# A change to a kernel

A Trainium2 kernel in raw Bass. Each change is traced through the code before it is run; then its result is given, and at the end why.

## The inputs

From the reference program:

~~~python
D_MODEL = 1024
BATCH = 1
SEQ = 256
DEPTH = 2
CHUNK = 64
SSM_WIDTH = D_MODEL // 4
SSM_GROUP = 16
SSM_GROUPS = SSM_WIDTH // SSM_GROUP
SSM_STATE = 64
GMLP_WIDTH = D_MODEL // 4
GMLP_HEADS = 4
GMLP_HEAD_DIM = GMLP_WIDTH // GMLP_HEADS
GMLP_WINDOW = 128
DIFF_WIDTH = D_MODEL // 2
DIFF_HEADS = 4
DIFF_VDIM = DIFF_WIDTH // DIFF_HEADS
DIFF_QK_DIM = DIFF_VDIM // 2
MIX_WIDTH = SSM_WIDTH + GMLP_WIDTH + DIFF_WIDTH
IN_COLS = SSM_WIDTH + 2 * GMLP_WIDTH + 3 * DIFF_WIDTH
D_FF = ((8 * D_MODEL // 3 + 127) // 128) * 128
CONV_WIDTH = 3
ROPE_THETA = 10000.0
Q_BLOCK = 128
EPS = 1e-6
DEPTH_2 = 1
HEAD_DIM = 64
BRANCH_WIDTH = D_MODEL // 2
A_GROUPS = ((128, 1), (512, 4), (2048, 16))
A_HEADS = BRANCH_WIDTH // HEAD_DIM
B_HEADS = BRANCH_WIDTH // HEAD_DIM
B_KV_HEADS = B_HEADS // 4
M_HEADS = 4
M_HEAD_DIM = BRANCH_WIDTH // M_HEADS
N_MEM = 256
GRID_W = 64
NORM_EPS = 1e-6
NEG_INF = -1e30
N_BRANCHES = 3
A_QKV = 3 * len(A_GROUPS) * A_HEADS * HEAD_DIM
def setup_inputs(seed=0):
    out = dict(first_inputs(seed))
    for name, value in second_inputs(seed + 1).items():
        if name != "x":
            out[name + "_2"] = value
    return out
def setup_inputs(seed=0):
    import zlib
    import numpy as np
    out = dict(_drawn_inputs(seed))
    spreads = {}
    factors = {'ssm_a_re': 64.0,
     'ssm_a_im': 22.256,
     'ssm_log_dt': 25.032,
     'ssm_b_re': 30.064,
     'ssm_b_im': 31.32,
     'ssm_c_re': 30.632,
     'ssm_c_im': 32.224,
     'ssm_b_glu': 46.296,
     'gmlp_v_g': 5.421,
     'gmlp_b_s': 4.666,
     'q_norm_g': 4.05,
     'k_norm_g': 4.53,
     'lambda_k1': 8.0,
     'subln_g': 3.681,
     'ffn_norm_g': 2.832,
     'b_merge_2': 14.395,
     'q_norm_2': 40.289,
     'k_norm_2': 58.074,
     'g_mem_2': 22.798,
     'conv_b': 2.998,
     'g_pre_2': 3.488,
     'w_br_a_2': 8.0,
     'g_post_2': 8.0}
    for name, (base, spread) in spreads.items():
        noise = np.random.default_rng([zlib.crc32(name.encode()), seed]).standard_normal(out[name].shape)
        drawn = base * np.exp(spread * noise) if base else spread * noise
        out[name] = __import__('jax').numpy.asarray(drawn.astype(out[name].dtype))
    for name, factor in factors.items():
        out[name] = (out[name] * factor).astype(out[name].dtype)
    return out
~~~

## The kernel

This version passes the check below. Parts that the changes do not touch are left out, as marked.

~~~python
from contextlib import ExitStack
import math
import numpy as np
import concourse.bass as bass
from concourse import mybir
P = 128
TOK, TT = 256, 2
D, KD = 1024, 8
LAYERS = 2
GROUPS, GCH, STATE = 16, 16, 64
ST = GROUPS * STATE // P
QKD, VD, DH = 64, 128, 4
# ... lines 13 to 22 left out
LAMBDA_INIT = [0.8 - 0.6 * math.exp(-0.3 * l) for l in range(LAYERS)]
CHUNKS = [("km", 8, 512), ("vm", 8, 512)]
for _l in range(LAYERS):
# ... lines 26 to 47 left out
for _l in range(LAYERS):
# ... lines 49 to 63 left out
for _n in range(NG):
    EMPTIED[f"av{_n}"] = [("av_ready", 2 * _n + 2)]
# ... lines 66 to 77 left out
COL, NCOL = spans(("are", 16), ("aim", 16), ("ldt", 16), ("gattn", 16), ("gffn", 16), ("dskip", 4),
                  ("bglu", 4), ("bs", 8), ("gpre", 8), ("gmem", 8), ("conv", LAYERS * 2 * FT * 4))
# ... lines 80 to 83 left out
def build(nc, weights, x, mem, cols, rows, lams, bmerge, consts, amask, bexp, cexp, wst, wglu, out, upto=99):
    with ExitStack() as ctx:
# ... lines 86 to 88 left out
        def sem(name):
            if name not in sems:
                sems[name] = ctx.enter_context(nc.semaphore(name))
            return sems[name]
# ... lines 93 to 95 left out
        xres = sbt(ctx, "xres", [P, TT, D])
        xn = sbt(ctx, "xn", [P, TT, D])
# ... lines 98 to 109 left out
        gss = sbt(ctx, "gss", [P, LAYERS, TT])
        gr = sbt(ctx, "gr", [P, LAYERS, TT])
# ... lines 112 to 115 left out
        nlam = sbt(ctx, "nlam", [P, LAYERS])
# ... lines 117 to 127 left out
        def wide(ap, n, dim=1):
            a = ap.unsqueeze(dim)
            shape = list(a.shape)
            shape[dim] = n
            return a.to_broadcast(shape)
# ... lines 133 to 135 left out
        cex = sbt(one, "cex", [P, 2, ST, 32])
        sp_ = sbt(one, "sp_", [P, 24, 16])
# ... lines 138 to 140 left out
        tab = sbt(one, "tab", [P, 2, ST, TOK])
        wglus = sbt(one, "wglus", [P, 2, 256])
        wsts = sbt(one, "wsts", [P, 4, P])
        pw = sbt(one, "pw", [P, 5, ST])
        ta = sbt(one, "ta", [P, 2, ST, 16])
        tb = sbt(one, "tb", [P, 2, ST, 16])
        tq = sbt(one, "tq", [P, 2, ST, 8])
        mix = ExitStack()
        one.enter_context(mix)
        bu = sbt(mix, "bu", [P, ST, 2, TOK])
# ... lines 151 to 206 left out
        NORM_GAIN = [("gmem", 0), ("gattn", 0), ("gffn", 0), ("gattn", 8), ("gffn", 8), ("gpre", 0)]
        def md_vn(h):
            return xn[:, :, 768 + h * 64:768 + (h + 1) * 64]
        def md_g(k):
            return md[:, 0, k, :]
        def merge_tanh(act, i):
            act.wait_ge(sem("gate_sum"), 2 * i + 2)
            act.activation(gt[:, :, 512 * i:512 * i + 512], gt[:, :, 512 * i:512 * i + 512], ACT.Tanh,
                           scale=0.5).then_inc(sem("gate_ready"), 1)
        def gate_sum(dve, i):
            nm = f"mg{i}"
            dve.wait_ge(pair_used, end_pair(nm))
            dve.wait_ge(sem(f"brow_landed{i % 2}"), 16 * (i // 2 + 1))
# ... lines 220 to 255 stand in the diff
            re, im = cex[:, 0, :, :], cex[:, 1, :, :]
            for o, (i_, k) in enumerate(((re, cr), (im, nci), (re, nci), (im, ncr))):
                link(eng.tensor_tensor(cf[:, o, :, :], i_, k, ALU.mult))
            eng.tensor_tensor(re, cf[:, 0, :, :], cf[:, 1, :, :], ALU.add).then_inc(sem("cex_ready"), 1)
            eng.tensor_tensor(im, cf[:, 2, :, :], cf[:, 3, :, :], ALU.add).then_inc(sem("cex_ready"), 1)
        @block.sync
# ... lines 262 to 275 stand in the diff
                    small(bex[:], bexp[0], "bex_landed")
                    small(cex[:], cexp[0], "cex_landed")
                    small(wsts[:], wst[0], "wst_landed")
                    small(wglus[:], wglu[0], "wglu_landed")
                if p == FIRST[chunk("up0_0")] + 6:
                    for s in ("y_done", "glu_done", "sgu_done"):
                        sp.wait_ge(sem(s), 1)
                    small(bex[:], bexp[1], "bex_landed")
                    small(cex[:], cexp[1], "cex_landed")
                    small(wsts[:], wst[1], "wst_landed")
                    small(wglus[:], wglu[1], "wglu_landed")
                if p == FIRST[chunk("gb")]:
                    sp.wait_ge(pair_used, end_pair("down1_1"))
                    small(ma[:], amask, "ma_landed")
                for i in range(6):
                    if p == (FIRST[chunk("mg1")] + 3 if i < 2 else FIRST[chunk(f"mg{i}")] + 2):
# ... lines 292 to 295 left out
                        small(brow[:, i % 2, :], bmerge[:, 512 * i:512 * i + 512].to_broadcast([P, 512]), f"brow_landed{i % 2}")
                if p + 1 == NPAIRS or (upto == 1 and p + 1 == FIRST[chunk("mq")]):
                    break
            if upto == 1:
                sp.wait_ge(sem("resid"), 4 * 2 * LAYERS)
                sp.dma_start(out.rearrange("(t p) d -> p t d", p=P), xres[:]).then_inc(sem("out_stored"), 16)
# ... lines 302 to 304 left out
            small(gpost[:], bmerge[:, 3 * D:4 * D].to_broadcast([P, D]), "gpost_landed")
            for t in range(TT):
                sp.wait_ge(sem("y_ready"), t + 1)
                sp.dma_start(out[t * P:(t + 1) * P, :], xn[:, t, :]).then_inc(sem("out_stored"), 16)
            sp.wait_ge(sem("out_stored"), 32)
        POOL_POST = (5, 7)
        def post_rotate(eng, l, s, products):
            mine = [x for x in range(ST) if (x in POOL_POST) == (s in POOL_POST)]
            name = "state_ready_pool" if s in POOL_POST else "state_ready"
            before = len(mine) * l + mine.index(s)
            if before:
                eng.wait_ge(sem(name), 2 * before)
            cc, ss = wide(tab[:, 0, s, :], 2), wide(tab[:, 1, s, :], 2)
            eng.tensor_tensor(products[:, 0, :, :], bu[:, s, :, :], cc, ALU.mult).then_inc(sem(name + "_p"), 1)
            eng.tensor_tensor(products[:, 1, :, :], bu[:, s, :, :], ss, ALU.mult).then_inc(sem(name + "_p"), 1)
            eng.wait_ge(sem(name + "_p"), 2 * before + 2)
            eng.tensor_tensor(bu[:, s, 0, :], products[:, 0, 0, :], products[:, 1, 1, :], ALU.subtract).then_inc(sem(name), 1)
            eng.tensor_tensor(bu[:, s, 1, :], products[:, 0, 1, :], products[:, 1, 0, :], ALU.add).then_inc(sem(name), 1)
# ... lines 323 to 332 left out
        def _(pe):
# ... lines 334 to 370 left out
            def norm_transposes(n):
# ... lines 372 to 377 left out
                for t in range(TT):
                    pe.wait_ge(sem("xn_ready"), 2 * n + t + 1)
                    for f in range(KD):
                        o = AUX[f // 2][:, (f % 2) * TOK + t * P:(f % 2) * TOK + (t + 1) * P]
                        m = pe.transpose(o, xn[:, t, f * P:(f + 1) * P], ident)
# ... lines 383 to 392 left out
            for l in range(LAYERS):
# ... lines 394 to 400 left out
                for s in range(ST):
                    if s >= 4:
                        pe.wait_ge(sem("bu_ready"), ST * l + s - 3)
# ... lines 404 to 410 left out
                def head_transposes(which, banks, n):
                    pe.wait_ge(sem("bu_ready"), ST * (l + 1))
                    pe.wait_ge(sem("rope_ready"), 4 * (2 * l + which + 1))
                    for h in range(DH):
                        for t in range(TT):
                            o = banks[h // 2][:, (h % 2) * TOK + t * P:(h % 2) * TOK + (t + 1) * P]
                            m = pe.transpose(o, xn[:, t, which * 512 + h * P:which * 512 + (h + 1) * P], ident)
# ... lines 418 to 472 left out
                pe.wait_ge(sem("cex_ready"), 2 * (l + 1))
                for ct in range(2):
                    for j in range(4):
                        s = 4 * ct + j
                        mine = [x for x in range(ST) if (x in POOL_POST) == (s in POOL_POST)]
                        pe.wait_ge(sem("state_ready_pool" if s in POOL_POST else "state_ready"), 2 * (len(mine) * l + mine.index(s) + 1))
                        for c in range(2):
                            m = pe.matmul(T1[32 * j:32 * j + 32, ct * TOK:(ct + 1) * TOK], cex[:, c, s, :], bu[:, s, c, :],
# ... lines 481 to 483 left out
                for f in range(2):
                    for t in range(TT):
                        m = pe.transpose(S0[:, f * TOK + t * P:f * TOK + (t + 1) * P], xn[:, t, 512 + f * P:512 + (f + 1) * P], ident)
                m.then_inc(sem("mix_tr"), 1)
                pe.wait_ge(sem("diff_ready"), 2 * (l + 1))
                for f in range(4):
                    for t in range(TT):
                        bank = (S1, T0)[f // 2]
                        m = pe.transpose(bank[:, (f % 2) * TOK + t * P:(f % 2) * TOK + (t + 1) * P],
                                         xn[:, t, f * P:(f + 1) * P], ident)
# ... lines 494 to 525 left out
            for f in range(2):
                for t in range(TT):
                    m = pe.transpose(S0[:, f * TOK + t * P:f * TOK + (t + 1) * P], xn[:, t, 256 + f * P:256 + (f + 1) * P], ident)
# ... lines 529 to 650 left out
        def _(act):
            at = [0]
            def hi_upto(n):
                while at[0] < min(n, stop_pair):
                    p = at[0]
                    act.wait_ge(raw_landed[p % RAW], 16 * (p // RAW + 1))
                    if p >= RING:
                        act.wait_ge(pair_used, p - RING + 1)
                    act.activation(whi[:, p % RING, :], raw[:, p % RAW, :], ACT.Copy).then_inc(hi_ready, 1)
                    at[0] += 1
            stop_pair = FIRST[chunk("mq")] if upto == 1 else NPAIRS
            n_sq = [0]
            def squares(n, src, t, half):
                if n_sq[0]:
                    act.wait_ge(sem("ssq_ready"), n_sq[0])
                n_sq[0] += 1
                act.activation(sqs[:, :], src[:, t, half * 512:(half + 1) * 512], ACT.Square,
                               accum_out=ssq[:, n, 2 * t + half:2 * t + half + 1]).then_inc(sem("ssq_ready"), 1)
            def norm_hi(n):
                g, o = NORM_GAIN[n]
                for f in range(KD):
                    if f % 2 == 0:
# ... lines 673 to 683 stand in the diff
                    squares(1, xres, t, half)
            act.wait_ge(sem("col_landed"), 16)
            norm_hi(0)
            act.activation(sp_[:, 0, :], col("ldt"), ACT.Exp).then_inc(sem("par_a"), 1)
            hi_upto(end_pair("km") - 2)
            act.wait_ge(sem("par_d"), 1)
            act.activation(sp_[:, 3, :], sp_[:, 1, :], ACT.Exp).then_inc(sem("par_a"), 1)
            act.activation(lamv[:, 2:4], lamv[:, 0:2], ACT.Exp).then_inc(sem("par_a"), 1)
            act.activation(lamv[:, 6:8], lamv[:, 4:6], ACT.Exp).then_inc(sem("par_a"), 1)
            act.activation(sp_[:, 6, :], sp_[:, 5, :], ACT.Sin).then_inc(sem("par_a"), 1)
            act.activation(sp_[:, 7, :], sp_[:, 5, :], ACT.Sin, scale=0.5).then_inc(sem("par_a"), 1)
            hi_upto(end_pair("km") + 1)
            for t in range(TT):
                act.wait_ge(pair_used, end_pair("km"))
                act.copy(kmT[:, 2 * t:2 * t + 2, :], PJ[0][:, t, :]).then_inc(sem("mem_ev"), 1)
            hi_upto(end_pair("vm") + 1)
            for t in range(TT):
                act.wait_ge(pair_used, end_pair("vm"))
                act.copy(vm[:, t, :], PJ[1][:, t, :]).then_inc(sem("mem_ev"), 1)
            for l in range(LAYERS):
                act.wait_ge(pair_used, FIRST[chunk(f"ssm_u{l}")])
                norm_hi(1 + 2 * l)
# ... lines 706 to 712 stand in the diff
                    if s % 2:
                        hi_upto(end_pair(f"ssm_u{l}") + 3 + s // 2)
                for i, nm in enumerate("qk"):
                    c = chunk(f"{nm}{l}")
                    hi_upto(end_pair(f"{nm}{l}") + 1)
                    act.wait_ge(pair_used, FIRST[c] + PAIRS[c])
                    for t in range(TT):
                        if t == 0 and (i or l):
                            act.wait_ge(sem("hss_ready"), 2 * l + i)
                        act.activation(hsq[:, t, :], PJ[BUF[c]][:, t, :], ACT.Square).then_inc(sem("hsq_ready"), 1)
                    if i == 1:
                        hi_upto(end_pair(f"k{l}") + 3)
                        act.wait_ge(sem("qk_tr"), 2 * l + 1)
# ... lines 726 to 728 left out
                hi_upto(end_pair(f"v{l}") + 2)
# ... lines 730 to 737 left out
                hi_upto(end_pair(f"gmlp{l}") + 2)
# ... lines 739 to 762 left out
                hi_upto(end_pair(f"gmlp{l}") + 3)
                exps(1)
                hi_upto(end_pair(f"gmlp{l}") + 4)
# ... lines 766 to 769 left out
                hi_upto(end_pair(f"gmlp{l}") + RING)
                for t in range(TT):
                    act.wait_ge(sem("da_o"), 2 * l + t + 1)
                    act.activation(hsq[:, t, :], xn[:, t, 0:512], ACT.Square).then_inc(sem("osq_ready"), 1)
# ... lines 774 to 788 left out
                for i in range(2):
                    nm = f"out{l}_{i}"
                    hi_upto(end_pair(nm) + (1 if i == 0 else RING))
                    for t in range(TT):
                        act.wait_ge(sem("resid"), 8 * l + 2 * i + t + 1)
                        squares(2 + 2 * l, xres, t, i)
# ... lines 795 to 811 left out
                for j in range(UNITS + 1):
                    if j < UNITS:
                        hi_upto(end_pair(f"up{l}_{j}") + 3)
                        unit_first(j)
                        hi_upto(end_pair(f"up{l}_{j}") + 4)
                    if j > 0:
                        unit_hi(j - 1)
                        if j < UNITS:
                            hi_upto(end_pair(f"up{l}_{j}") + 5)
                    if j < UNITS:
                        unit_gelu(j)
                for i in range(2):
                    nm = f"down{l}_{i}"
                    hi_upto(end_pair(nm) + (1 if i == 0 else RING))
                    for t in range(TT):
                        if l == LAYERS - 1 and upto == 1:
                            continue
                        act.wait_ge(sem("resid"), 8 * l + 4 + 2 * i + t + 1)
                        squares(3 + 2 * l, xres, t, i)
# ... lines 831 to 834 left out
            hi_upto(end_pair("mq") + 1)
# ... lines 836 to 838 left out
            hi_upto(end_pair("bq") + 1)
# ... lines 840 to 842 left out
            hi_upto(end_pair("bkv") + 1)
# ... lines 844 to 854 left out
            hi_upto(end_pair("gb") + 2)
# ... lines 856 to 862 left out
            hi_upto(end_pair("gm") + 2)
            gate_tanh("gm", sm2)
            for c, nm in enumerate(A_CHUNKS):
                for j in range(4):
                    n = 4 * c + j
                    hi_upto(F2 + n + 3)
                    if j == 1 and c >= 7:
                        g = c - 7
                        act.wait_ge(pair_used, end_pair(f"av{g}"))
                        for t in range(TT):
                            act.copy(va[:, g, t, :], PJ[buf(f"av{g}")][:, t, :]).then_inc(sem("av_ready"), 1)
# ... lines 874 to 894 left out
            hi_upto(F3 + 2)
            act.wait_ge(sem("a_tr"), 12)
            gate_tanh("ga", rt)
            for n in range(24):
                hi_upto(F3 + n + 3)
# ... lines 900 to 913 left out
            hi_upto(F3 + 24 + RING)
# ... lines 915 to 917 left out
            hi_upto(FIRST[chunk("wo0")] + 3)
# ... lines 919 to 921 left out
            for i in range(2):
                nm = f"wo{i}"
                hi_upto(end_pair(nm) + 1)
# ... lines 925 to 931 left out
        def _(pool):
# ... lines 933 to 935 left out
            def link(ins):
                steps[0] += 1
                ins.then_inc(sem("pool_chain"), 1)
                pool.wait_ge(sem("pool_chain"), steps[0])
            def power(out_, in_, n, width, signal):
                link(pool.tensor_scalar(out_, in_, 1.0 / width, EPS, ALU.mult, ALU.add))
                pool.tensor_tensor(out_, out_, mhalf[:, 0:n], ALU.pow).then_inc(sem(signal), 1)
            def norm_rstd(n):
                pool.wait_ge(sem("ssq_ready"), 4 * (n + 1))
                link(pool.tensor_tensor(ssm1[:, n, :], ssq[:, n, 0:4:2], ssq[:, n, 1:4:2], ALU.add))
                power(rstd[:, n, :], ssm1[:, n, :], 2, D, "rstd_ready")
            def pre_rotate(l, s):
                pool.wait_ge(sem("bu_ready"), ST * l + s + 1)
                if ST * l + s:
                    pool.wait_ge(sem("pre_rot"), 2 * (ST * l + s))
                if l and s == 0:
                    pool.wait_ge(sem("state_ready_pool"), 2 * len(POOL_POST) * l)
                cc, ss = wide(tab[:, 0, s, :], 2), wide(tab[:, 1, s, :], 2)
                pool.tensor_tensor(mp[:, 0, :, :], bu[:, s, :, :], cc, ALU.mult).then_inc(sem("pool_chain"), 1)
                pool.tensor_tensor(mp[:, 1, :, :], bu[:, s, :, :], ss, ALU.mult).then_inc(sem("pool_chain"), 1)
                steps[0] += 2
                pool.wait_ge(sem("pool_chain"), steps[0])
                pool.tensor_tensor(bu[:, s, 0, :], mp[:, 0, 0, :], mp[:, 1, 1, :], ALU.add).then_inc(sem("pre_rot"), 1)
                pool.tensor_tensor(bu[:, s, 1, :], mp[:, 0, 1, :], mp[:, 1, 0, :], ALU.subtract).then_inc(sem("pre_rot"), 1)
            norm_rstd(0)
# ... lines 961 to 967 stand in the diff
                for s in range(ST):
                    pre_rotate(l, s)
                    if s in (3, 5):
                        pool.wait_ge(sem("hss_ready"), 2 * l + s // 2)
                        power(hr[:, s // 5, 0:16], hss[:, :], 16, QKD, "hr_ready")
                    if s == 7:
                        pool.wait_ge(sem("gss_ready"), 2 * (l + 1))
                        power(gr[:, l, :], gss[:, l, :], 2, 256, "gr_ready")
                for s in POOL_POST:
                    pool.wait_ge(sem("scanned"), 2 * (ST * l + s + 1))
                    pool.wait_ge(sem("pre_rot"), 2 * ST * (l + 1))
                    post_rotate(pool, l, s, mp)
                pool.wait_ge(sem("oss_ready"), l + 1)
                power(hr[:, 0, 0:8], hss[:, 0:8], 8, VD, "or_ready")
                norm_rstd(2 + 2 * l)
                for j in range(UNITS):
                    pool.wait_ge(sem("ffn_gelu"), UNITS * l + j + 1)
                    if j >= 2 or l:
# ... lines 986 to 995 stand in the diff
            pool.wait_ge(sem("bhss_ready"), 1)
            power(hr[:, 0, 0:16], hss[:, 0:16], 16, HD, "bhr_ready")
            pool.wait_ge(sem("bhss_ready"), 2)
            power(hr[:, 1, 0:4], hss[:, 0:4], 4, HD, "bhr_ready")
            for c in range(6):
                if c:
                    pool.wait_ge(sem("a_tr"), 2 * c)
                else:
                    pool.wait_ge(sem("b_tr"), 1)
                for t in range(TT):
                    pool.wait_ge(sem("rot_terms"), 4 * c + 2 * t + 2)
                    c8, s8 = (xn[:, t, i * 512:(i + 1) * 512].rearrange("p (g d) -> p g d", g=8) for i in range(2))
                    o8 = rt[:, t, :].rearrange("p (g d) -> p g d", g=8)
                    pool.tensor_tensor(o8[:, :, 0:32], c8[:, :, 0:32], s8[:, :, 32:64], ALU.subtract).then_inc(sem("a_rope"), 1)
                    pool.tensor_tensor(o8[:, :, 32:64], c8[:, :, 32:64], s8[:, :, 0:32], ALU.add).then_inc(sem("a_rope"), 1)
            for i in range(6):
# ... lines 1012 to 1014 left out
                for t in range(TT):
# ... lines 1016 to 1020 left out
                    pool.tensor_tensor(m, m, gt[:, t, at:at + 512], ALU.add).then_inc(sem("merged_b" if b == "b" else "merged_ready"), 1)
            norm_rstd(6)
        @block.vector
        def _(dve):
# ... lines 1025 to 1027 left out
            def link(ins):
                steps[0] += 1
                ins.then_inc(sem("dve_chain"), 1)
                dve.wait_ge(sem("dve_chain"), steps[0])
            def lo_upto(n):
                while at[0] < min(n, stop_pair):
                    p = at[0]
                    dve.wait_ge(hi_ready, p + 1)
                    dve.tensor_tensor(wlo[:, p % RING, :], raw[:, p % RAW, :], whi[:, p % RING, :].bitcast(F32),
                                      ALU.subtract).then_inc(lo_ready, 1)
                    at[0] += 1
            def norm_scale(n, src):
                dve.wait_ge(sem("rstd_ready"), n + 1)
                for t in range(TT):
                    dve.tensor_scalar(xn[:, t, :], src[:, t, :], rstd[:, n, t:t + 1], None, ALU.mult).then_inc(sem("xn_ready"), 1)
            def norm_lo(n):
                g, o = NORM_GAIN[n]
                for f in range(KD):
                    dve.wait_ge(sem("xt_hi"), KD * n + f // 2 * 2 + 2)
                    dve.scalar_tensor_tensor(out=xtl[:, f, :], in0=AUX[f // 2][:, (f % 2) * TOK:(f % 2 + 1) * TOK],
                                             scalar=col(g, o + f, 1), in1=xth[:, f, :].bitcast(F32),
                                             op0=ALU.mult, op1=ALU.subtract).then_inc(sem("xt_lo"), 1)
            norm_scale(0, xn)
            lo_upto(2)
            norm_lo(0)
            v = [sp_[:, i, :] for i in range(24)]
# ... lines 1054 to 1058 left out
            link(dve.tensor_scalar(v[4], v[4], 12582912.0, None, ALU.add))
            link(dve.tensor_scalar(v[4], v[4], -12582912.0, None, ALU.add))
# ... lines 1061 to 1064 left out
            for cc in (c1, c2, c3):
                link(dve.scalar_tensor_tensor(out=v[5], in0=v[4], scalar=-cc, in1=src_, op0=ALU.mult, op1=ALU.add))
# ... lines 1067 to 1069 left out
            lamrow = bu[:, 0, :, :].rearrange("p c t -> p (c t)")
            for l in range(LAYERS):
                for i, (a, b) in enumerate((("lq1", "lk1"), ("lq2", "lk2"))):
                    ra, rb = (lamrow[:, LAM[z][0] + 64 * l:LAM[z][0] + 64 * l + 64] for z in (a, b))
                    link(dve.tensor_tensor_reduce(sqs2[:, :], ra, rb, 1.0, 0.0,
                                                  ALU.mult, ALU.add, lamv[:, 4 * i + l:4 * i + l + 1]))
            dve.sem_inc(sem("par_d"), 1)
# ... lines 1077 to 1079 left out
            for t, k in ((0, 4), (1, 2)):
                dve.tensor_copy(maskb[:, t, :].rearrange("p (h n) -> p h n", h=k),
                                wide(cs("mdiff")[:, 0:128] if t == 0 else cs("mdiff")[:, 128:384], k)).then_inc(sem("maskb_ready"), 1)
            cosv = cs("cos").rearrange("p (t d) -> p t d", t=TT)
            sinv = cs("sin").rearrange("p (t d) -> p t d", t=TT)
            for l in range(LAYERS):
# ... lines 1086 to 1089 left out
            for l in range(LAYERS):
                link(dve.tensor_tensor(nlam[:, l:l + 1], lamv[:, 6 + l:7 + l], lamv[:, 2 + l:3 + l], ALU.subtract))
                link(dve.tensor_scalar(nlam[:, l:l + 1], nlam[:, l:l + 1], -LAMBDA_INIT[l], None, ALU.add))
            are, aim = col("are"), col("aim")
            link(dve.tensor_tensor(v[13], v[7], v[7], ALU.mult))
            link(dve.tensor_scalar(v[8], v[13], -2.0, 1.0, ALU.mult, ALU.add))
            link(dve.tensor_tensor(v[14], v[3], v[8], ALU.mult))
            link(dve.tensor_tensor(v[15], v[3], v[6], ALU.mult))
            link(dve.tensor_scalar(v[14], v[14], -1.0, None, ALU.add))
            link(dve.tensor_tensor(v[16], are, are, ALU.mult))
            link(dve.tensor_tensor(v[17], aim, aim, ALU.mult))
            link(dve.tensor_tensor(v[16], v[16], v[17], ALU.add))
            link(dve.reciprocal(v[16], v[16]))
            link(dve.tensor_tensor(v[17], v[14], are, ALU.mult))
            link(dve.tensor_tensor(v[18], v[15], aim, ALU.mult))
            link(dve.tensor_tensor(v[17], v[17], v[18], ALU.add))
            link(dve.tensor_tensor(v[9], v[17], v[16], ALU.mult))
            link(dve.tensor_tensor(v[17], v[15], are, ALU.mult))
            link(dve.tensor_tensor(v[18], v[14], aim, ALU.mult))
            link(dve.tensor_tensor(v[17], v[17], v[18], ALU.subtract))
            link(dve.tensor_tensor(v[10], v[17], v[16], ALU.mult))
# ... lines 1111 to 1118 stand in the diff
                for i, (g, tb_) in enumerate((("qg", cosv), ("qg", sinv), ("kg", cosv), ("kg", sinv))):
                    link(dve.tensor_tensor(ropeq[:, i, :, :], tb_, wide(row(g, 64 * l, 64), TT), ALU.mult))
# ... lines 1121 to 1127 stand in the diff
                norm_lo(1 + 2 * l)
                lo_upto(end_pair(f"ssm_u{l}") + 1)
                c = chunk(f"ssm_u{l}")
                dve.wait_ge(pair_used, FIRST[c] + PAIRS[c])
                dve.tensor_copy(uT[:, :, :], PJ[BUF[c]][:, 0, :]).then_inc(sem("u_ready"), 1)
                lo_upto(end_pair(f"ssm_u{l}") + 3)
                def qk_norm_rope(i, nm):
                    c = chunk(f"{nm}{l}")
                    pj = PJ[BUF[c]]
                    lo_upto(end_pair(f"{nm}{l}") + 1)
                    dve.wait_ge(sem("hsq_ready"), 4 * l + 2 * i + 2)
                    if i or l:
                        dve.wait_ge(sem("hr_ready"), 2 * l + i)
                    for t in range(TT):
                        m = dve.tensor_reduce(hss[:, 8 * t:8 * t + 8], hsq[:, t, :].rearrange("p (g d) -> p g d", g=8), AX.X, ALU.add)
# ... lines 1143 to 1149 left out
                    for t in range(TT):
                        g8 = pj[:, t, :].rearrange("p (g d) -> p g d", g=8)
                        dve.tensor_tensor(qn[:, t, :].rearrange("p (g d) -> p g d", g=8), g8,
                                          wide(hr[:, i, 8 * t:8 * t + 8], QKD, 2), ALU.mult).then_inc(sem("qn_ready"), 1)
                    dve.wait_ge(sem("qn_ready"), 2 * (2 * l + i + 1))
                    for t in range(TT):
                        q8 = qn[:, t, :].rearrange("p (g d) -> p g d", g=8)
                        t2 = hsq[:, t, :].rearrange("p (g d) -> p g d", g=8)
                        o8 = xn[:, t, 512 * i:512 * i + 512].rearrange("p (g d) -> p g d", g=8)
                        cg, sg = (wide(ropeq[:, 2 * i + j, t, :], 8) for j in range(2))
# ... lines 1160 to 1163 left out
                        dve.tensor_tensor(o8[:, :, 0:32], q8[:, :, 0:32], t2[:, :, 32:64], ALU.subtract).then_inc(sem("rope_ready"), 1)
                        dve.tensor_tensor(o8[:, :, 32:64], q8[:, :, 32:64], t2[:, :, 0:32], ALU.add).then_inc(sem("rope_ready"), 1)
                def ssm_scan(s):
                    dve.wait_ge(sem("pre_rot"), 2 * (ST * l + s + 1))
                    r = sp_[:, 3, 8 * l + s:8 * l + s + 1].to_broadcast([P, TOK])
                    for c in range(2):
                        dve.tensor_tensor_scan(bu[:, s, c, :], r, bu[:, s, c, :], 0.0, ALU.mult, ALU.add).then_inc(sem("scanned"), 1)
                    if s in POOL_POST:
                        return
                    dve.wait_ge(sem("scanned"), 2 * (ST * l + s + 1))
# ... lines 1174 to 1181 left out
                def combine(b):
# ... lines 1183 to 1188 left out
                    link(dve.tensor_tensor(p1, p1, wide(st_[:, b, 7, 0:k], 512 // k, 2), ALU.mult))
                    dve.tensor_tensor(sm[:, b % 2, 1, :], sm[:, b % 2, 1, :], sm[:, b % 2, 0, :], ALU.add).then_inc(sem("da_w"), 1)
                def out_scale(t):
                    dve.wait_ge(sem("da_pv"), 3 * l + (1 if t == 0 else 3))
                    for b in ((0,) if t == 0 else (1, 2)):
                        k = len(DB[b][1])
                        a = DB[b][1][0] * VD
                        o = xn[:, t, a:a + k * VD].rearrange("p (h n) -> p h n", h=k)
                        i = PJ[buf(f"gmlp{l}")][:, t, a:a + k * VD].rearrange("p (h n) -> p h n", h=k)
                        m = dve.tensor_tensor(o, i, wide(st_[:, b, 6, 0:k], VD, 2), ALU.mult)
# ... lines 1199 to 1218 left out
                for t in range(TT):
                    dve.scalar_tensor_tensor(out=xn[:, t, 768:1024], in0=PJ[BUF[c]][:, t, 256:512], scalar=gr[:, l, t:t + 1],
# ... lines 1221 to 1232 left out
                for h in range(4):
                    dve.scalar_tensor_tensor(out=xn[:, :, 512 + h * 64:576 + h * 64],
                                             in0=T0[:, h * P:(h + 1) * P].rearrange("p (t d) -> p t d", t=TT),
                                             scalar=col("bs", 4 * l + h, 1), in1=ug[:, :, h * 64:(h + 1) * 64],
                                             op0=ALU.add, op1=ALU.mult).then_inc(sem("sgu_ready"), 1)
                dve.wait_ge(sem("y_done"), l + 1)
                for f in range(2):
                    dve.scalar_tensor_tensor(out=md[:, 1, f, :], in0=uT[:, f, :], scalar=col("dskip", 2 * l + f, 1),
                                             in1=T1[:, f * TOK:(f + 1) * TOK], op0=ALU.mult, op1=ALU.add).then_inc(sem("ypre_ready"), 1)
                dve.wait_ge(sem("osq_ready"), 2 * (l + 1))
                dve.wait_ge(sem("hr_ready"), 2 * (l + 1))
                dve.tensor_reduce(hss[:, 0:8], hsq[:, :, :].rearrange("p t (g d) -> p (t g) d", g=4), AX.X, ALU.add)\
# ... lines 1245 to 1247 left out
                dve.tensor_tensor(xtl[:, 2:4, :], S0[:, :].rearrange("p (f d) -> p f d", f=2), xth[:, 2:4, :].bitcast(F32),
                                  ALU.subtract).then_inc(sem("mix_lo"), 1)
                dve.wait_ge(sem("or_ready"), l + 1)
                a8 = xn[:, :, 0:512]
                for t in range(TT):
                    a4 = xn[:, t, 0:512].rearrange("p (g d) -> p g d", g=4)
                    link(dve.tensor_tensor(a4, a4, wide(hr[:, 0, 4 * t:4 * t + 4], VD, 2), ALU.mult))
                    dve.tensor_tensor(a4, a4, wide(row("sub", VD * l, VD), 4), ALU.mult).then_inc(sem("diff_ready"), 1)
                dve.wait_ge(sem("mix_hi"), 4 * l + 3)
                for i, bank in enumerate((S1, T0)):
                    dve.tensor_tensor(xtl[:, 4 + 2 * i:6 + 2 * i, :], bank[:, :].rearrange("p (f d) -> p f d", f=2),
                                      xth[:, 4 + 2 * i:6 + 2 * i, :].bitcast(F32), ALU.subtract).then_inc(sem("mix_lo"), 1)
                dve.wait_ge(sem("tanh_ready"), 2 * (l + 1))
                dve.scalar_tensor_tensor(out=md[:, 2, :, :], in0=md[:, 1, :, :], scalar=1.0, in1=md[:, 0, :, :],
                                         op0=ALU.add, op1=ALU.mult).then_inc(sem("glu_prod"), 1)
                dve.wait_ge(sem("mix_hi"), 4 * (l + 1))
                dve.scalar_tensor_tensor(out=xtl[:, 0:2, :], in0=md[:, 2, :, :], scalar=0.5, in1=xth[:, 0:2, :].bitcast(F32),
                                         op0=ALU.mult, op1=ALU.subtract).then_inc(sem("mix_lo"), 1)
                def residual(nm, i, ahead):
# ... lines 1267 to 1269 left out
                    for t in range(TT):
                        dve.tensor_tensor(xres[:, t, 512 * i:512 * i + 512], PJ[BUF[c]][:, t, :],
                                          xres[:, t, 512 * i:512 * i + 512], ALU.add).then_inc(sem("resid"), 1)
                residual(f"out{l}_0", 0, 1)
                residual(f"out{l}_1", 1, RING)
                norm_scale(2 + 2 * l, xres)
                norm_lo(2 + 2 * l)
                def unit_taps(j):
                    c = chunk(f"up{l}_{j}")
                    n0 = 4 * (UNITS * l + j)
                    for tap, sh in ((1, 1), (0, 2)):
                        for i in range(4):
# ... lines 1282 to 1286 left out
                            dve.scalar_tensor_tensor(
# ... lines 1288 to 1290 left out
                                op0=ALU.mult, op1=ALU.add).then_inc(sem("conv_m" if tap == 1 else "conv_d"), 1)
                def unit_lo(j):
                    dve.wait_ge(sem("ht_hi"), UNITS * l + j + 1)
                    dve.tensor_tensor(htl[:, 2 * j:2 * j + 2, :], gtd[:, j % 2, :, :], hth[:, 2 * j:2 * j + 2, :].bitcast(F32),
                                      ALU.subtract).then_inc(sem("ht_lo"), 1)
# ... lines 1296 to 1306 left out
            norm_scale(5, xres)
# ... lines 1308 to 1310 left out
            for i, (g, tb) in enumerate((("qn2", aco), ("qn2", asi), ("kn2", aco), ("kn2", asi))):
                dve.tensor_tensor(tabq[:, i, :, :], tb, wide(row(g), TT), ALU.mult).then_inc(sem("tabq_ready"), 1)
            lo_upto(end_pair("bq") + 1)
            def head_norm_rope(heads, squares_, source, sq_sem, n_sq, which, temp, outs, sems_):
                w = heads * HD
                dve.wait_ge(sem(sq_sem), n_sq)
                for t in range(TT):
                    m = dve.tensor_reduce(hss[:, heads * t:heads * t + heads], squares_(t).rearrange("p (g d) -> p g d", g=heads),
                                          AX.X, ALU.add)
# ... lines 1320 to 1324 left out
                for t in range(TT):
                    g8 = source(t).rearrange("p (g d) -> p g d", g=heads)
                    x8 = temp(t, 0).rearrange("p (g d) -> p g d", g=heads)
                    dve.tensor_tensor(x8, g8, wide(hr[:, which, heads * t:heads * t + heads], HD, 2), ALU.mult).then_inc(sem(sems_[0]), 1)
                dve.wait_ge(sem(sems_[0]), 2)
                for t in range(TT):
                    x8 = temp(t, 0).rearrange("p (g d) -> p g d", g=heads)
                    t8 = temp(t, 1).rearrange("p (g d) -> p g d", g=heads)
                    link(dve.tensor_tensor(t8, x8, wide(tabq[:, 2 * which + 1, t, :], heads), ALU.mult))
                    link(dve.tensor_tensor(x8, x8, wide(tabq[:, 2 * which, t, :], heads), ALU.mult))
                    x16 = temp(t, 0).rearrange("p (g d) -> p g d", g=2 * heads)
                    t16 = temp(t, 1).rearrange("p (g d) -> p g d", g=2 * heads)
                    for o in outs(t, x16, t16):
                        o16, xx, tt_ = o
                        dve.tensor_tensor(o16[:, :, 0:16], xx[:, :, 0:16], tt_[:, :, 16:32], ALU.subtract).then_inc(sem(sems_[1]), 1)
                        dve.tensor_tensor(o16[:, :, 16:32], xx[:, :, 16:32], tt_[:, :, 0:16], ALU.add).then_inc(sem(sems_[1]), 1)
            head_norm_rope(BH, lambda t: sm2[:, t, 0:512], lambda t: PJ[buf("bq")][:, t, :], "bsq_ready", 2, 0,
                           lambda t, i: xn[:, t, 512 * i:512 * i + 512],
# ... lines 1343 to 1345 left out
            def twice(t, x, z):
                out_ = []
                for h in range(2):
                    for c in range(2):
                        a = 256 + P * h + HD * c
                        out_.append((xn[:, t, a:a + HD].rearrange("p (g d) -> p g d", g=2), x[:, 2 * h:2 * h + 2, :], z[:, 2 * h:2 * h + 2, :]))
# ... lines 1352 to 1354 left out
            head_norm_rope(2, lambda t: pT2[:, t, 0, :], lambda t: PJ[buf("bkv")][:, t, 0:P], "bksq_ready", 2, 1,
                           lambda t, i: xn[:, t, P * i:P * i + P], twice, ("bkn_ready", "bkrope_ready"))
            def silu(nm, th):
                i = SILU_ORDER.index(nm)
                for t in range(TT):
                    dve.wait_ge(sem("th_ready"), 2 * i + t + 1)
                    dve.scalar_tensor_tensor(out=gat[:, i, t, :], in0=th[:, t, 0:512], scalar=1.0, in1=PJ[buf(nm)][:, t, :],
                                             op0=ALU.add, op1=ALU.mult).then_inc(sem("silu_ready"), 1)
# ... lines 1363 to 1366 left out
            def rot_terms(c):
# ... lines 1368 to 1373 left out
                for t in range(TT):
                    g8 = PJ[buf(nm)][:, t, :].rearrange("p (g d) -> p g d", g=8)
                    for i, tb in enumerate((cosv, sinv)):
                        o8 = xn[:, t, i * 512:(i + 1) * 512].rearrange("p (g d) -> p g d", g=8)
                        dve.tensor_tensor(o8, g8, wide(tb[:, t, :], 8), ALU.mult).then_inc(sem("rot_terms"), 1)
# ... lines 1379 to 1408 left out
            for n in range(24):
# ... lines 1410 to 1412 left out
                for k in a_slots(n):
                    if k < AH * TT:
# ... lines 1415 to 1421 left out
                        dve.tensor_tensor_reduce(sm2[:, k % 2, 0:512].rearrange("p (g n) -> p g n", g=2),
                                                 S0[:, :].rearrange("p (g n) -> p g n", g=2), mk, 1.0, BIG, ALU.add, ALU.max,
                                                 sx[:, k % 4, 4:5]).then_inc(sem("a_max"), 1)
                        dve.tensor_tensor_reduce(sm2[:, k % 2, 512:768], S1[:, 0:TOK], ma[:, 3 * TOK:4 * TOK], 1.0, BIG, ALU.add,
# ... lines 1426 to 1441 left out
            for i in range(6):
                dve.wait_ge(sem("o_hi"), i + 1)
                dve.scalar_tensor_tensor(out=otl[:, 2 * i:2 * i + 2, :], in0=OBANKS[i % 4][:, :].rearrange("p (f n) -> p f n", f=2),
                                         scalar=0.5, in1=oth[:, 2 * i:2 * i + 2, :].bitcast(F32),
                                         op0=ALU.mult, op1=ALU.subtract).then_inc(sem("o_lo"), 1)
            for i, b in enumerate(BRANCH_ORDER):
# ... lines 1448 to 1453 left out
                for t in range(TT):
                    g = gt[:, t, at_:at_ + 512]
                    o = merged[:, t, 512 * n:512 * n + 512] if b[0] == "a" else g
                    dve.scalar_tensor_tensor(out=o, in0=g, scalar=1.0, in1=PJ[buf(nm)][:, t, :],
                                             op0=ALU.add, op1=ALU.mult).then_inc(sem("y_gated"), 1)
            for i in range(4):
                dve.wait_ge(sem("m_hi"), i + 1)
                dve.scalar_tensor_tensor(out=xtl[:, 2 * i:2 * i + 2, :], in0=AUX[i][:, :].rearrange("p (f n) -> p f n", f=2),
                                         scalar=0.5, in1=xth[:, 2 * i:2 * i + 2, :].bitcast(F32),
                                         op0=ALU.mult, op1=ALU.subtract).then_inc(sem("m_lo"), 1)
            for i in range(2):
# ... lines 1465 to 1467 left out
                for t in range(TT):
                    dve.tensor_copy(xn[:, t, 512 * i:512 * i + 512], PJ[buf(nm)][:, t, :]).then_inc(sem("wo_ev"), 1)
# ... lines 1470 to 1472 left out
            for t in range(TT):
                link(dve.scalar_tensor_tensor(out=xn[:, t, :], in0=xn[:, t, :], scalar=rstd[:, 6, t:t + 1], in1=gpost[:, :],
                                              op0=ALU.mult, op1=ALU.mult))
                dve.tensor_tensor(xn[:, t, :], xn[:, t, :], xres[:, t, :], ALU.add).then_inc(sem("y_ready"), 1)
# ... lines 1477 to 1501 left out
def layout(i):
# ... lines 1503 to 1505 left out
    for l in range(LAYERS):
# ... lines 1507 to 1529 left out
    for (nm, k, n), first, pairs in zip(CHUNKS, FIRST, PAIRS):
        per = 1024 // n
        weights[first:first + pairs] = tiles[nm].reshape(pairs, per, P, n).transpose(0, 2, 1, 3).reshape(pairs, P, 1024)
# ... lines 1533 to 1547 left out
    put("conv", conv.reshape(LAYERS, 4, 2 * FT, P).transpose(0, 2, 1, 3))
# ... lines 1549 to 1553 left out
    bexp = np.zeros((LAYERS, P, 2, 2, P), np.float32)
    cexp = np.zeros((LAYERS, P, 2, ST, 32), np.float32)
# ... lines 1556 to 1560 left out
    return {
        "weights": weights, "x": i["x"].reshape(TOK, D), "mem": i["mem_2"].reshape(TOK, D), "cols": cols, "rows": rows,
# ... lines 1563 to 1566 left out
        "wglu": np.ascontiguousarray(i["ssm_w_glu"].reshape(LAYERS, 2, P, 256).transpose(0, 2, 1, 3)),
# ... lines 1568 to 1578 left out
~~~

## The check

Each version is built for the chip and then run in the instruction-level simulator with its race detector on. The run must end, and the outputs must be finite and agree with the reference within bounds. A version can fail by a data race, a semaphore race, a deadlock, NaN or inf, wrong values, a read of memory that it has not written, or a refusal by the build. The simulator fills memory that was never written with NaN and refuses most reads of bytes that still belong to an earlier tile.

## Change 1, to the kernel above

~~~diff
--- before.py
+++ after.py
@@ -220,36 +220,38 @@
             for t in range(TT):
                 dve.tensor_tensor(gt[:, t, 512 * i:512 * i + 512], PJ[buf(nm)][:, t, :], brow[:, i % 2, :],
                                   ALU.add).then_inc(sem("gate_sum"), 1)
-        def tables(eng, link, l, tmp):
+        def table_base(pool, link, l):
             lo8 = slice(8 * l, 8 * l + 8)
-            link(eng.tensor_copy(pw[:, 0, :], sp_[:, 8, lo8]))
-            link(eng.tensor_copy(pw[:, 1, :], sp_[:, 6, lo8]))
-            for tt_ in (tb, ta):
-                link(eng.memset(tt_[:, 0, :, 0:1], 1.0))
-                link(eng.memset(tt_[:, 1, :, 0:1], 0.0))
-                n = 1
-                while n < 16:
-                    c, s_ = tt_[:, 0, :, 0:n], tt_[:, 1, :, 0:n]
-                    C, S = wide(pw[:, 0, :], n, 2), wide(pw[:, 1, :], n, 2)
-                    for u, w, op, o in ((C, S, ALU.subtract, 0), (S, C, ALU.add, 1)):
-                        link(eng.tensor_tensor(tq[:, 0, :, 0:n], c, u, ALU.mult))
-                        link(eng.tensor_tensor(tq[:, 1, :, 0:n], s_, w, ALU.mult))
-                        link(eng.tensor_tensor(tt_[:, o, :, n:2 * n], tq[:, 0, :, 0:n], tq[:, 1, :, 0:n], op))
-                    link(eng.tensor_tensor(pw[:, 2, :], pw[:, 0, :], pw[:, 0, :], ALU.mult))
-                    link(eng.tensor_tensor(pw[:, 3, :], pw[:, 1, :], pw[:, 1, :], ALU.mult))
-                    link(eng.tensor_tensor(pw[:, 4, :], pw[:, 0, :], pw[:, 1, :], ALU.mult))
-                    link(eng.tensor_tensor(pw[:, 0, :], pw[:, 2, :], pw[:, 3, :], ALU.subtract))
-                    link(eng.tensor_tensor(pw[:, 1, :], pw[:, 4, :], pw[:, 4, :], ALU.add))
-                    n *= 2
-            av = [wide(ta[:, i, :, :], 16, 3) for i in range(2)]
-            bv_ = [wide(tb[:, i, :, :], 16, 2) for i in range(2)]
-            o = [tab[:, i, :, :].rearrange("p s (a b) -> p s a b", a=16) for i in range(2)]
-            for i, j, k, op in ((0, 1, 0, ALU.subtract), (0, 1, 1, ALU.add)):
-                eng_first = (av[0], bv_[0]) if k == 0 else (av[1], bv_[0])
-                eng_second = (av[1], bv_[1]) if k == 0 else (av[0], bv_[1])
-                link(eng.tensor_tensor(o[k], *eng_first, ALU.mult))
-                link(eng.tensor_tensor(tmp, *eng_second, ALU.mult))
-                link(eng.tensor_tensor(o[k], o[k], tmp, op))
+            link(pool.tensor_copy(pw[:, 0, :], sp_[:, 8, lo8]))
+            link(pool.tensor_copy(pw[:, 1, :], sp_[:, 6, lo8]))
+        def table_factor(pool, link, tt_):
+            link(pool.memset(tt_[:, 0, :, 0:1], 1.0))
+            link(pool.memset(tt_[:, 1, :, 0:1], 0.0))
+            n = 1
+            while n < 16:
+                c, s_ = tt_[:, 0, :, 0:n], tt_[:, 1, :, 0:n]
+                C, S = wide(pw[:, 0, :], n, 2), wide(pw[:, 1, :], n, 2)
+                for u, w, op, o in ((C, S, ALU.subtract, 0), (S, C, ALU.add, 1)):
+                    link(pool.tensor_tensor(tq[:, 0, :, 0:n], c, u, ALU.mult))
+                    link(pool.tensor_tensor(tq[:, 1, :, 0:n], s_, w, ALU.mult))
+                    link(pool.tensor_tensor(tt_[:, o, :, n:2 * n], tq[:, 0, :, 0:n], tq[:, 1, :, 0:n], op))
+                link(pool.tensor_tensor(pw[:, 2, :], pw[:, 0, :], pw[:, 0, :], ALU.mult))
+                link(pool.tensor_tensor(pw[:, 3, :], pw[:, 1, :], pw[:, 1, :], ALU.mult))
+                link(pool.tensor_tensor(pw[:, 4, :], pw[:, 0, :], pw[:, 1, :], ALU.mult))
+                link(pool.tensor_tensor(pw[:, 0, :], pw[:, 2, :], pw[:, 3, :], ALU.subtract))
+                link(pool.tensor_tensor(pw[:, 1, :], pw[:, 4, :], pw[:, 4, :], ALU.add))
+                n *= 2
+        def table_product(pool, link, l, s, tmp):
+            av = [wide(ta[:, i, s:s + 2, :], 16, 3) for i in range(2)]
+            bv_ = [wide(tb[:, i, s:s + 2, :], 16, 2) for i in range(2)]
+            o = [tab[:, i, s:s + 2, :].rearrange("p s (a b) -> p s a b", a=16) for i in range(2)]
+            for k, first, second, op in ((0, (av[0], bv_[0]), (av[1], bv_[1]), ALU.subtract),
+                                         (1, (av[1], bv_[0]), (av[0], bv_[1]), ALU.add)):
+                pool.tensor_tensor(o[k], *first, ALU.mult).then_inc(sem("tab_p"), 1)
+                pool.tensor_tensor(tmp[:, k], *second, ALU.mult).then_inc(sem("tab_p"), 1)
+                pool.wait_ge(sem("tab_p"), 16 * l + 2 * s + 2 * k + 2)
+                pool.tensor_tensor(o[k], o[k], tmp[:, k], op).then_inc(sem("tab_ready"), 1)
+            pool.wait_ge(sem("tab_ready"), 8 * l + s + 2)
         def fold_coefficient(eng, link, l, cf):
             eng.wait_ge(sem("cex_landed"), 16 * (l + 1))
             cr, ci, nci, ncr = (wide(sp_[:, r, 8 * l:8 * l + 8], 32, 2) for r in (9, 10, 11, 12))
@@ -262,14 +264,16 @@
         def _(sp):
             def small(dst, src, s):
                 sp.dma_start(dst, src).then_inc(sem(s), 16)
-            small(xn[:], mem.rearrange("(t p) d -> p t d", p=P), "mem_landed")
+            for t in range(TT):
+                small(xn[:, t, :], mem[t * P:(t + 1) * P, :], f"mem_landed{t}")
             small(cst[:], consts, "cst_landed")
             small(colv[:], cols, "col_landed")
-            small(xres[:], x.rearrange("(t p) d -> p t d", p=P), "x_landed")
             for p in range(NPAIRS):
                 if p >= RAW:
                     sp.wait_ge(lo_ready, p - RAW + 1)
                 sp.dma_start(raw[:, p % RAW, :], weights[p]).then_inc(raw_landed[p % RAW], 16)
+                if p == 2:
+                    small(xres[:], x.rearrange("(t p) d -> p t d", p=P), "x_landed")
                 if p == 3:
                     small(rowv[:], rows.to_broadcast([P, NROW]), "row_landed")
                     small(bu[:, 0, :, :].rearrange("p c t -> p (c t)"), lams.to_broadcast([P, NLAM]), "lam_landed")
@@ -673,11 +677,11 @@
                         act.wait_ge(sem("xt_tr"), 4 * n + f // 2 + 1)
                     act.activation(xth[:, f, :], AUX[f // 2][:, (f % 2) * TOK:(f % 2 + 1) * TOK], ACT.Copy,
                                    scale=col(g, o + f, 1)).then_inc(sem("xt_hi"), 1)
-            hi_upto(2)
-            act.wait_ge(sem("mem_landed"), 16)
             for t in range(TT):
+                act.wait_ge(sem(f"mem_landed{t}"), 16)
                 for half in range(2):
                     squares(0, xn, t, half)
+            hi_upto(2)
             act.wait_ge(sem("x_landed"), 16)
             for t in range(TT):
                 for half in range(2):
@@ -706,7 +710,7 @@
                 hi_upto(end_pair(f"ssm_u{l}") + 2)
                 if l == 0:
                     act.wait_ge(sem("cex_ready"), 2)
-                    act.wait_ge(sem("tab_ready"), 1)
+                    act.wait_ge(sem("tab_ready"), 8)
                 for s in range(ST):
                     act.wait_ge(sem("bu_done"), ST * l + s + 1)
                     act.copy(bu[:, s, :, :], AUX[s % 4][:, :]).then_inc(sem("bu_ready"), 1)
@@ -961,7 +965,11 @@
             norm_rstd(1)
             pool.wait_ge(sem("par_done"), 1)
             fold_coefficient(pool, link, 0, bu[:, 4:6, :, :].rearrange("p s c (a b) -> p (s c) a b", b=32))
-            pool.wait_ge(sem("tab_ready"), 1)
+            table_base(pool, link, 0)
+            table_factor(pool, link, tb)
+            table_factor(pool, link, ta)
+            for s in range(0, ST, 2):
+                table_product(pool, link, 0, s, bu[:, 2:4, :, :].rearrange("p k c (a b) -> p k c a b", a=16))
             for l in range(LAYERS):
                 if l > 0:
                     norm_rstd(1 + 2 * l)
@@ -986,10 +994,17 @@
                         pool.wait_ge(sem("ht_lo"), UNITS * l + j - 1)
                     pool.tensor_tensor(gtd[:, j % 2, :, :], acc[:, j % 2, 0:2, :], acc[:, j % 2, 2:4, :],
                                        ALU.mult).then_inc(sem("gated"), 1)
-                    if j == 1 and l + 1 < LAYERS:
-                        tables(pool, link, l + 1, xn[:, :, :].rearrange("p t (s a b) -> p (t s) a b", s=4, a=16))
-                        pool.memset(pw[:, 0, :], 0.0).then_inc(sem("tab_ready"), 1)
-                        fold_coefficient(pool, link, l + 1, xn[:, 0, :].rearrange("p (o a b) -> p o a b", o=4, b=32))
+                    if l + 1 < LAYERS:
+                        if j == 1:
+                            table_base(pool, link, l + 1)
+                            table_factor(pool, link, tb)
+                        if j == 2:
+                            table_factor(pool, link, ta)
+                        if 3 <= j < 3 + ST // 2:
+                            table_product(pool, link, l + 1, 2 * (j - 3),
+                                          xn[:, 0, :].rearrange("p (k c a b) -> p k c a b", k=2, c=2, a=16))
+                        if j == 3 + ST // 2:
+                            fold_coefficient(pool, link, l + 1, xn[:, 0, :].rearrange("p (o a b) -> p o a b", o=4, b=32))
             if upto == 1:
                 return
             norm_rstd(5)
@@ -1111,8 +1126,6 @@
             link(dve.tensor_scalar(v[11], v[10], -1.0, None, ALU.mult))
             link(dve.tensor_scalar(v[12], v[9], -1.0, None, ALU.mult))
             dve.sem_inc(sem("par_done"), 1)
-            tables(dve, link, 0, bu[:, 0:4, :, :].rearrange("p s c (a b) -> p (s c) a b", a=16))
-            dve.sem_inc(sem("tab_ready"), 1)
             lo_upto(end_pair("km") + 1)
             lo_upto(end_pair("vm") - 2)
             for l in range(LAYERS):
@@ -1121,7 +1134,7 @@
                 dve.wait_ge(sem("wst_landed"), 16 * (l + 1))
                 dve.memset(wsts[64:128, :, 0:64], 0.0).then_inc(sem("wst_ready"), 1)
                 dve.wait_ge(sem("xt_tr"), 4 * (1 + 2 * l))
-                dve.wait_ge(sem("tab_ready"), l + 1)
+                dve.wait_ge(sem("cex_ready"), 2 * (l + 1))
                 norm_scale(1 + 2 * l, xres)
                 if l == 0:
                     lo_upto(end_pair("vm") + 1)
~~~

### Trace

1. Hunks, in order:
 - `tables` is split into `table_base` (writes `pw`, reads `sp_` rows 8 and 6), `table_factor` (`ta` or `tb`, `tq`, `pw`) and `table_product` (`tab[:, :, s:s+2]`, `tmp`, new sem `tab_p`, and `tab_ready` now counting 8 per layer).
 - SP: the `mem` load becomes two DMAs into `xn[:, t, :]` on `mem_landed0/1`; the `x` load moves after pair 2.
 - ACT: `hi_upto(2)` moves behind the squares of norm 0.
 - ACT: `tab_ready` wait goes from 1 to 8.
 - Pool, layer 0: builds the tables itself, scratch `bu[:, 2:4]`.
 - Pool, FFN of layer 0: the layer 1 tables and the fold are spread over j = 1..7, scratch `xn[:, 0, :]`.
 - DVE: `tables` and its `sem_inc` go.
 - DVE: the wait before `norm_scale(1 + 2 * l, xres)` becomes `cex_ready >= 2 * (l + 1)`.

2. Counts of `tab_p`. Each call gives 4 increments. At l=0, s=0 the waits are 2 and 4. At s=2, 4 are already there and the waits are 2*2+0+2 = 6 and 8. At s=6, 12 are there and the waits are 14 and 16. At l=1 the base is 16, and the first wait is 18 after 16+2 increments. Every wait equals the number issued so far by the same engine, so no later increment can meet it early.

3. Counts of `tab_ready`. Two per call; the wait is `8 * l + s + 2`: 2, 4, 6, 8 for s = 0, 2, 4, 6, then 10 to 16. ACT's wait for 8 means all four layer 0 products. The removed `dve.sem_inc(sem("tab_ready"), 1)` and `pool.memset(pw...)` increments leave no second producer in printed lines.

4. Hazards inside a product. Does k=1 disturb k=0 while its last subtraction runs? k=0 writes `o[0]` and reads `tmp[:, 0]`; k=1 writes `o[1]` and `tmp[:, 1]`. They are disjoint. The next call rewrites `tmp[:, 0]` only after `pool.wait_ge(sem("tab_ready"), 8 * l + s + 2)`. The Trainium skill warns that consecutive Pool instructions are no barrier between cores; here every dependent read sits behind a semaphore wait.

5. Shapes. `tab[:, i, s:s+2, :]` is [P,2,256], viewed as [P,2,16,16]. `av` is [P,2,16,16] with step 0 last, `bv_` the same shape with step 0 in the third dim. `bu[:, 2:4]` is [P,2,2,256], viewed as [P,2,2,16,16], so `tmp[:, k]` is [P,2,16,16]. `xn[:, 0, :]` has 1024 = 2*2*16*16 elements. All operands are SBUF, legal for GpSimd, with one partition dim and three free dims.

6. Arithmetic. The old loop ran `(tb, ta)`, with `pw` reaching the 16th power after `tb`. The new layer 0 calls are `tb`, then `ta`; layer 1 does `tb` at j=1 and `ta` at j=2, and no printed line touches `pw` between. For k=0 the product is av0*bv0 - av1*bv1, for k=1 av1*bv0 + av0*bv1, as before.

7. Are `sp_` rows 6 and 8 ready for Pool? Row 8 is written by `link(dve.tensor_scalar(v[8], ...))`. Row 6 is written by ACT, and DVE reads v[6] for v[15] before `dve.sem_inc(sem("par_done"), 1)`. The exact `par_a` wait is in left-out lines, but it had to cover that DVE read already. Pool waits for `par_done >= 1` first.

8. Layer 0 scratch. `fold_coefficient` uses `bu[:, 4:6]`, the lambdas are in `bu[:, 0]`, and the tables use `bu[:, 2:4]`: three disjoint ranges. The next writer of `bu` is `act.copy(bu[:, s, :, :], AUX...)`, which waits for `cex_ready >= 2` and `tab_ready >= 8`. The eighth `tab_ready` comes behind the last read of `tmp`. Closed.

9. Readers of `tab`. Pool's `pre_rotate` follows its own wait for 8. Does DVE, which no longer builds the table, read it unordered in `post_rotate`? `ssm_scan` waits for `pre_rot >= 2 * (ST * l + s + 1)`, and those increments come from Pool instructions issued after its `tab_ready` wait. The order carries over. In layer 1 the same chain stands behind `tab_ready` 16. Overwriting `tab` from j=3 comes later than the old j=1, and `ffn_gelu` stands behind the scan, state matmuls, residual and norm of layer 0.

10. UNITS and the spread. D_FF = 2816 is 22 tiles, and `htl[:, 2 * j:2 * j + 2, :]` takes two per unit, so 11 units. Products run at j = 3, 4, 5, 6 with s = 0, 2, 4, 6 and the fold at j = 7, all below 11. `ta`, `tb`, `tq`, `pw`, `tab` and `cex` are allocated from `one`, before the nested `mix`, so memory reused after `mix` does not cover them.

11. Layer 1 scratch in `xn[:, 0, :]`. The transposes of norm 2 read `xn` before the up projection, so `ffn_gelu >= 2` or more stands behind them. The squares of this phase read `xres`. The next writer is `norm_scale(3, xres)`. Does `cex_ready >= 4` cover the table scratch? The fold at j=7 comes after Pool waited for `tab_ready` 16; its two final adds read `cf` and give increments 3 and 4. The wait covers both uses. This would fail if the fold came first, as it does in layer 0, but there the scratch is `bu`, and `xn` is guarded by `xt_tr >= 4`.

12. Can that wait deadlock? Fold 1 needs `cex_landed` 32, loaded at `FIRST[chunk("up0_0")] + 6` after `y_done`, `glu_done` and `sgu_done`, all from the mixing part. Pool reaches j=7 on `ffn_gelu` 8 and `ht_lo` 6, which ACT and DVE supply before layer 1. At layer 0, fold 0 needs `par_done`, the first `cex` load and `norm_rstd(1)`; DVE gives `par_done` before waiting. No cycle.

13. Start. Each `xn[:, t, :]` DMA has its own semaphore, full count 16, which suits the Trainium skill's rule of one semaphore per transfer in flight. ACT waits for half t before squaring it. `norm_scale(0, xn)` waits for `rstd_ready`, behind `ssq_ready >= 4`, so both loads and all four reads are ordered before DVE's in-place write.

14. The later `x` load: SP reaches p=2 either freely or, if RAW is 2, after `lo_ready >= 1`. ACT runs `hi_upto(2)` before `x_landed`, and DVE's `lo_upto(2)` needs only `rstd_ready` 1 from norm 0. For RAW of 1, p=2 needs `lo_ready` 2, also given by those calls. `xres` is next read by ACT's squares after the wait; the DVE read follows through `rstd_ready` 2. If hidden lines waited on `mem_landed`, they would hang; the printed consumers are all converted.

15. `pool_chain`: layer 0 table links raise `steps` and the semaphore together, each with a wait; products do not use it. `pre_rotate` adds 2 to both. Two more semaphore names are added in total; the full count cannot be formed.

16. Weighing. No fault is found. The riskiest access is Pool's scratch in `xn[:, 0, :]` across j = 3..7, with DVE's `tab_ready` wait gone; `dve.wait_ge(sem("cex_ready"), 2 * (l + 1))` closes it because the fold is last there. Next is DVE's read of the Pool-built `tab`, closed by the `pre_rot` wait. The forecast is that the version passes.

Verdict before the run: it passes the check (chance of passing: 89 in 100).

### Result

The version passed the check.

## Why change 1 passed

A near version failed with a semaphore race:

~~~text
SemaphoreRace: Activation (I-7391) waits for semaphore $108 mem_landed >= 16, which can be met by SP (I-52) (incremented it to 16) and also by SP (I-53) (incremented it to 32): on hardware the wait may pass after either.
~~~

From that version to this one:

~~~diff
--- before.py
+++ after.py
@@ -266,5 +266,5 @@
                 sp.dma_start(dst, src).then_inc(sem(s), 16)
             for t in range(TT):
-                small(xn[:, t, :], mem[t * P:(t + 1) * P, :], "mem_landed")
+                small(xn[:, t, :], mem[t * P:(t + 1) * P, :], f"mem_landed{t}")
             small(cst[:], consts, "cst_landed")
             small(colv[:], cols, "col_landed")
@@ -679,5 +679,5 @@
                                    scale=col(g, o + f, 1)).then_inc(sem("xt_hi"), 1)
             for t in range(TT):
-                act.wait_ge(sem("mem_landed"), 16 * (t + 1))
+                act.wait_ge(sem(f"mem_landed{t}"), 16)
                 for half in range(2):
                     squares(0, xn, t, half)
~~~

The easiest place to break is the load of `mem`, now two DMAs in flight together from SP. The near version put both on `mem_landed`, and ACT waited for `16 * (t + 1)`. The message says the wait for `mem_landed >= 16` can be met by SP (I-52) and also by SP (I-53). The two DMAs are likely the t = 0 and t = 1 loads.

The Trainium skill's page on DMA gives the reason: a DMA's increments come from up to 16 engines that finish independently, so two DMAs in flight on one semaphore can fill the count before the first has landed. It asks for one semaphore per in-flight slot. The message supplies the checker's form of the same rule.

This version issues each half on `f"mem_landed{t}"`, and ACT waits with `act.wait_ge(sem(f"mem_landed{t}"), 16)` before `squares(0, xn, t, half)`. Each semaphore has one producer and its full count is 16. DVE's in-place `norm_scale(0, xn)` stays behind `rstd_ready`, which Pool gives after `ssq_ready >= 4`, so both loads and all four squares precede it. The moved `x` load keeps its own `x_landed`, and `hi_upto(2)` stands before that wait, so the pairs ahead of it can move. Nothing here was run on a chip.

The trace in hindsight. The forecast was right. Step 13 decided it for the place the near version exposes: one semaphore per half, full count 16. Steps 2 to 4 and 8 to 12 close the table move, and their counts recount correctly (`tab_p` waits 2 to 32, `tab_ready` 8 and 16).

Step 14 is false where it says `lo_upto(2)` "needs only `rstd_ready` 1 from norm 0": it also waits for `hi_ready` 1 and 2, through `dve.wait_ge(hi_ready, p + 1)`. ACT's `hi_upto(2)` before `x_landed` supplies them, so the conclusion stands.

Step 7 rested on a left-out `par_a` wait, step 10 on an inferred UNITS of 11, and step 14 on an unknown RAW and on no hidden `mem_landed` wait. The pass settles these for the simulator. Step 16 ranked the `xn` scratch riskiest; no run tests that.

To carry over. When one DMA is split into several in flight so that a consumer can start early, check that each part has its own semaphore and that its consumer waits for that one's full 16; rising thresholds on a shared semaphore do not tell which part landed.
